# A change to a kernel

A Trainium2 kernel in raw Bass. Each change is traced through the code before it is run; then its result is given, and at the end why.

## The inputs

From the reference program:

~~~python
D_MODEL = 1024
BATCH = 1
SEQ = 256
DEPTH = 2
CHUNK = 64
HEAD_DIM = 64
N_Q_HEADS = 8
N_KV_HEADS = 2
ATTN_WIDTH = N_Q_HEADS * HEAD_DIM
KV_WIDTH = N_KV_HEADS * HEAD_DIM
WINDOW = 128
WINDOW_CHUNKS = WINDOW // CHUNK
ROPE_DIM = HEAD_DIM // 4
ROPE_THETA = 500000.0
CONV_WIDTH = D_MODEL // 2
CONV_KERNEL = 31
SSM_WIDTH = D_MODEL // 2
SSM_GROUP = 16
SSM_GROUPS = SSM_WIDTH // SSM_GROUP
SSM_STATE = 64
N_BRANCH = 3
D_FF = -(-8 * D_MODEL // (3 * 256)) * 256
EPS = 1e-6
DT_MIN = 1e-3
DT_MAX = 1e-1
NEG_INF = -1e30
OFF_K = ATTN_WIDTH
OFF_V = OFF_K + KV_WIDTH
OFF_CA = OFF_V + KV_WIDTH
OFF_CB = OFF_CA + CONV_WIDTH
OFF_SU = OFF_CB + CONV_WIDTH
OFF_G = OFF_SU + SSM_WIDTH
IN_WIDTH = OFF_G + N_BRANCH * D_MODEL
kernel_name = "hybrid_swa_conformer_s5_adaln_trunk"
~~~

The reference program's inputs, by name, type and shape:

~~~text
x: float32 [1, 256, 1024]
c: float32 [1, 1024]
positions: int32 [1, 256]
w_mod: float32 [2, 1024, 6144]
b_mod: float32 [2, 6144]
norm1_g: float32 [2, 1024]
w_in: float32 [2, 1024, 5376]
attn_sinks: float32 [2, 8]
w_attn_o: float32 [2, 512, 1024]
conv_dw_w: float32 [2, 31, 512]
conv_dw_b: float32 [2, 512]
conv_ln_g: float32 [2, 512]
conv_ln_b: float32 [2, 512]
conv_pw_w: float32 [2, 512, 1024]
ssm_a_re: float32 [2, 32, 64]
ssm_a_im: float32 [2, 32, 64]
ssm_log_dt: float32 [2, 32]
ssm_b_re: float32 [2, 32, 64, 16]
ssm_b_im: float32 [2, 32, 64, 16]
ssm_c_re: float32 [2, 32, 16, 64]
ssm_c_im: float32 [2, 32, 16, 64]
ssm_d: float32 [2, 512]
ssm_glu_a: float32 [2, 512, 1024]
ssm_glu_b: float32 [2, 512, 1024]
w_out: float32 [2, 1024, 1024]
norm2_g: float32 [2, 1024]
w_ffn_in: float32 [2, 1024, 5632]
w_ffn_out: float32 [2, 2816, 1024]
final_norm_g: float32 [1024]
~~~

## The kernel

This version passes the check below. Parts that the changes do not touch are left out, as marked.

~~~python
from contextlib import ExitStack
import numpy as np
import concourse.bass as bass
from concourse import mybir
ALU = mybir.AluOpType
ACT = mybir.ActivationFunctionType
F32 = mybir.dt.float32
F32R = mybir.dt.float32r
I32 = mybir.dt.int32
AX_X = mybir.AxisListType.X
P = 128
D = 1024
T = 256
DEPTH = 2
DK = D // P
# ... lines 16 to 18 left out
CHUNK = 64
# ... lines 20 to 23 left out
CT = CW // P
ST = 16
# ... lines 26 to 30 left out
ROPE_DIM = 16
# ... lines 32 to 41 left out
R_BMOD, R_N1, R_N2, R_DWB, R_LNG, R_LNB, R_D, R_ARE, R_AIM, R_FIN, R_C = 0, 48, 56, 64, 68, 72, 76, 80, 96, 112, 120
M_SH1, M_SC1, M_G1, M_SH2, M_SC2, M_G2 = 0, 8, 16, 24, 32, 40
def block_names():
# ... lines 45 to 49 left out
    for n in range(FK // 2):
        names += [("fg", n), ("fu", n)]
        if n:
            names += [("fo", n - 1)]
    return names + [("fo", FK // 2 - 1)]
# ... lines 55 to 66 stand in the diff
CONV_NORM_AT = 17
MOD_AT = {5 + n: (1, n) for n in range(DK)} | {14 + n: (2, n) for n in range(DK)}
NEXT_MOD_AT = {AT[("fg", 1)] + 3 * n: (0, n) for n in range(DK)}
# ... lines 70 to 75 stand in the diff
def lo_engine(i):
    return "pool" if NAMES[i][0] not in ("wo", "fg", "fu", "fo") else "dve"
# ... lines 78 to 90 left out
    count, slot_of, landed, after = [0] * N_RAW, {}, {}, {}
# ... lines 92 to 105 left out
UNIT_OF = [(l, i, n) for l in range(DEPTH) for i in range(NB) if NAMES[i][0] != "fo" for n in range(N_UNITS.get(NAMES[i][0], 1))]
# ... lines 107 to 109 left out
        self.sem, self.n = sem, 0
# ... lines 111 to 114 left out
def trunk(nc, A, out):
    with ExitStack() as ctx:
        def sb(name, shape, dt=F32):
            return ctx.enter_context(nc.sbuf_tensor(name, shape, dt))
        def sem(name):
            return ctx.enter_context(nc.semaphore(name))
        bank = [ctx.enter_context(nc.psum_tensor(f"bank{n}", [P, 512], F32)) for n in range(8)]
        b_mod, b_y = bank[2], bank[3]
        b_bu = [bank[4], bank[5]]
        b_s, b_t = bank[6], bank[7]
# ... lines 125 to 129 left out
        hhi = sb("hhi", [P, DK, T], F32R)
        hlo = sb("hlo", [P, DK, T], F32R)
# ... lines 132 to 137 left out
        prod = [sb(f"prod{n}", [P, 4, T]) for n in range(2)]
        u_ssm = sb("u_ssm", [P, CT, T])
# ... lines 140 to 143 left out
        kT = sb("kT", [P, T])
        vv = sb("vv", [P, 3, P])
        rtmp = m[:, 0:2, :]
        pr = h[:, 4:6, :].rearrange("p a b -> p (a b)").rearrange("p (t k) -> p t k", t=4)
# ... lines 148 to 154 stand in the diff
        iota = sb("iota", [P, T])
        ident = sb("ident", [P, P])
        ones = sb("ones", [P, P])
        rot = sb("rot", [P, P])
        consts = sb("consts", [P, 16])
# ... lines 160 to 163 left out
        vec = [sb(f"vec{l}", [P, P]) for l in range(DEPTH)]
# ... lines 165 to 167 left out
        modv = sb("modv", [P, 48])
        scale1 = sb("scale1", [P, DK])
        scale2 = sb("scale2", [P, DK])
# ... lines 171 to 176 left out
        bt = uc_flat[:, 0:512].rearrange("p (a s i) -> p a s i", a=2, i=GROUP)
        bsrc = uc_flat[:, 512:1024].rearrange("p (s i) -> p s i", i=2 * GROUP)
# ... lines 179 to 184 stand in the diff
        esink = sb("esink", [P, 4])
        rden = sb("rden", [P, 4])
        posi = modrow[:, 0:T].bitcast(I32)
        s_const, s_const2, s_bc, s_x = sem("const_landed"), sem("late_const_landed"), sem("bc_landed"), sem("x_landed")
        s_rows = [sem(f"rows_landed{l}") for l in range(DEPTH)]
        s_land = [sem(f"raw_landed{n}") for n in range(N_RAW)]
        s_hi, s_unit, s_modused = sem("hi_ready"), sem("unit_ready"), sem("mod_weights_used")
        s_lo = {"pool": sem("lo_ready_pool"), "dve": sem("lo_ready_dve")}
        s_dve, s_act = sem("dve_step"), sem("act_step")
        s_out = sem("out_stored")
        ldt_spread, vec_tr, vec_cp, x_tr, x_cp, silu_c, c_ready = (
            sem(n) for n in "ldt_spread vec_tr vec_cp x_tr x_cp silu_c c_ready".split())
        mod_row, mod_tr, mod_ready = (
# ... lines 198 to 207 stand in the diff
            sem(n) for n in "sigb_ready uc_ready conv_ready csum_ready mean_ready cent_ready csq_ready cvar_ready cstd_ready cnorm_ready csilu_ready c_hi c_lo".split())
        gate_ready, ao_read, cp_read, glsig_ready, gl_read, gl_done = (
            sem(n) for n in "gate_ready ao_read cp_read glsig_ready gl_read gl_done".split())
        x_mid, x_next, silu_ready, act_ready, act_hi, act_lo, ffn_sum = (
            sem(n) for n in "x_mid x_next silu_ready act_ready act_hi act_lo ffn_sum".split())
        prep_exp, prep_ang, prep_mag, prep_arg, prep_sin, bc_src, bc_tr, bc_cp = (
            sem(n) for n in "prep_exp prep_ang prep_mag prep_arg prep_sin bc_src bc_tr bc_cp".split())
        rope_ang, rope_sin, rope_tab, tab_ang, tab_sin, tab_ready = (
            sem(n) for n in "rope_ang rope_sin rope_tab tab_ang tab_sin tab_ready".split())
        fin_ready, fin_tr, fin_cp = (
            sem(n) for n in "fin_ready fin_tr fin_cp".split())
# ... lines 219 to 223 left out
        def _(sp):
            sp.dma_start(ident[:, :], A["c_ident"]).then_inc(s_const, 16)
            sp.dma_start(consts[:, :], A["c_small"]).then_inc(s_const, 16)
# ... lines 227 to 298 left out
        def _(pe):
            mm = nc.tensor.matmul
            def hi_lo(o, w_hi, w_lo, a_hi, a_lo, start, stop):
                mm(o, w_hi, a_hi, start=start, stop=False, skip_group_check=True)
                mm(o, w_hi, a_lo, start=False, stop=False, skip_group_check=True)
                return mm(o, w_lo, a_hi, start=False, stop=stop, skip_group_check=True)
            def unit_bank(l, i, n=0):
                b = l * BANKS + BANK0[i] + n
                if b >= 2:
                    pl, pi, pn = UNIT_OF[b - 2]
# ... lines 309 to 315 stand in the diff
                        "glb": (glsig_ready, 4 * pl + 2 * kn + pn + 1), "gla": (gl_read, 4 * pl + 2 * kn + pn + 1),
                        "wo": (x_mid, 4 * pl + kn + 1), "fg": (silu_ready, NF * pl + kn + 1), "fu": (act_ready, NF * pl + kn + 1),
                    }[kind]
                    pe.wait_ge(done, value)
                return bank[b % 2]
            def mod_block(l, ng, k):
# ... lines 322 to 325 left out
                elif k == 0:
                    pe.wait_ge(mod_ready, MOD_NO[item] // DK)
# ... lines 328 to 336 left out
            def mean_square(n):
                if n == 0:
                    pe.wait_ge(s_const2, 16 * 5)
                elif n % 2:
                    pe.wait_ge(y_used, n + 1)
# ... lines 342 to 375 stand in the diff
                    o = (b_s, b_t, b_s)[c]
                    if c == 2:
                        pe.wait_ge(rope_ready, 3 * l + 1)
                    for j in range(2 if c < 2 else 1):
# ... lines 380 to 385 stand in the diff
                p = slice(g * HEAD, (g + 1) * HEAD)
                if r == 0:
                    pe.wait_ge(rope_ready, 3 * l + 3)
                else:
                    pe.wait_ge(ex_ready, n)
                for t in range(4):
# ... lines 392 to 394 left out
                    else:
                        for c in range(2):
                            last = mm(o[c * CHUNK:(c + 1) * CHUNK, :], qT[p, t, P + c * CHUNK:P + (c + 1) * CHUNK],
                                      kT[p, CHUNK * (c + 1):CHUNK * (c + 1) + KEYS], start=(t == 0), stop=(t == 3), skip_group_check=True)
                last.then_inc(sc_ready, 1)
            def probs_t(l, r):
# ... lines 401 to 407 stand in the diff
                    last = nc.tensor.transpose(b_t[:, t * P:(t + 1) * P], pr[:, t, :], ident[:, :])
                last.then_inc(pt_ready, 1)
            def attend(l, r):
                n = 4 * l + r
# ... lines 412 to 419 stand in the diff
                else:
                    for c in range(2):
                        last = mm(o[:, :, c * CHUNK:(c + 1) * CHUNK], vv[:, 1 + c, p], pT[:, :, c * CHUNK:(c + 1) * CHUNK],
# ... lines 423 to 432 left out
            def bc_transposes(l, n):
                pe.wait_ge(bc_src, 4 * l + n + 1)
# ... lines 435 to 441 stand in the diff
                last.then_inc(bc_tr, 1)
            def main_block(l, i, mid):
                kind, n = NAMES[i]
                mi = l * NB + i
                W, V = whi[mi % N_HI], wlo[mi % N_LO]
                pe.wait_ge(s_lo[lo_engine(i)], LO_NO[(l, i)] + 1)
# ... lines 448 to 466 stand in the diff
                        pe.wait_ge({"ao": at_lo, "cp": c_lo, "glb": ys_lo}[kind], {"ao": 4 * (l + 1), "cp": l + 1, "glb": l + 1}[kind])
                    for half in range(2):
                        o = unit_bank(l, i, half)
# ... lines 470 to 473 left out
                        last.then_inc(s_unit, 1)
# ... lines 475 to 492 left out
                else:
# ... lines 494 to 500 left out
                    last.then_inc(s_unit, 1)
            pe.wait_ge(s_const, 32)
            for l in range(DEPTH):
# ... lines 504 to 512 left out
                if l == 0:
                    pe.wait_ge(s_x, 32)
                    for k in range(DK):
                        for j in range(2):
                            last = nc.tensor.transpose(bank[4 + k // 2][:, (k % 2) * T + j * P:(k % 2) * T + (j + 1) * P],
                                                       h[:, 4 * j + k // 2, (k % 2) * P:(k % 2 + 1) * P], ident[:, :])
                        if k % 2:
# ... lines 520 to 530 stand in the diff
                        mod_columns(n)
# ... lines 532 to 535 left out
                    if i - 1 in ATTN_AT:
# ... lines 537 to 560 stand in the diff
        @block.gpsimd
        def _(pool):
            for l in range(DEPTH):
                for i in range(NB):
# ... lines 565 to 568 left out
                    if mi >= N_LO:
                        pool.wait_ge(s_unit, used(mi - N_LO))
                    nc.gpsimd.tensor_tensor(wlo[mi % N_LO][:, :], raw[SLOT[("main", l, i)]][:, :], whi[mi % N_HI][:, :].bitcast(F32),
                                            ALU.subtract).then_inc(s_lo["pool"], 1)
        @block.scalar
        def _(act):
            step = Steps(s_act)
            fn = nc.scalar.activation
            def halves(ap):
                return ap.rearrange("p (c t) -> p c t", c=2)
            def hi(mi):
# ... lines 580 to 583 left out
                if mi >= N_HI:
                    act.wait_ge(s_unit, used(mi - N_HI))
                fn(whi[mi % N_HI][:, :], raw[SLOT[item]][:, :], ACT.Copy).then_inc(s_hi, 1)
            def unit(l, i, n=0):
# ... lines 588 to 608 stand in the diff
                    act.wait_ge(mod_tr, n)
                fn(modrow[:, :], b_mod[:, :], ACT.Copy).then_inc(mod_row, 1)
            def prep(l):
                fn(small[:, 0, :], ldv[l][:, :], ACT.Exp).then_inc(prep_exp, 1)
                act.wait_ge(prep_ang, l + 1)
                fn(small[:, 3, :], small[:, 2, :], ACT.Exp).then_inc(prep_mag, 1)
                act.wait_ge(prep_arg, l + 1)
                fn(small[:, 6, :], small[:, 5, :], ACT.Sin)
                fn(small[:, 7, :], small[:, 5, :], ACT.Sin, scale=0.5).then_inc(prep_sin, 1)
            def bc_copy(l, n):
                act.wait_ge(bc_tr, 4 * l + n + 1)
                src = b_y[:, :].rearrange("p (c s) -> p c s", c=CT)
                if n < 2:
                    fn(bl[:, n], src, ACT.Copy).then_inc(bc_cp, 1)
                elif n == 2:
                    fn(cl[:, 0], src, ACT.Copy)
                    fn(cl[:, 1], src, ACT.Copy, scale=-1.0).then_inc(bc_cp, 1)
                else:
                    fn(cl[:, 2], src, ACT.Copy, scale=-1.0).then_inc(bc_cp, 1)
            def table(l, n):
                q = slice(4 * n, 4 * n + 4)
                act.wait_ge(tab_ang, 4 * l + n + 1)
                fn(stab[:, q, :], m[:, :, :], ACT.Sin, scale=2 * PI_LOW)
                fn(ctab[:, q, :], m[:, :, :], ACT.Sin, scale=PI_LOW).then_inc(tab_sin, 1)
# ... lines 633 to 653 left out
            def conv_silu(l):
                act.wait_ge(cvar_ready, l + 1)
                fn(mean[:, :], b_t[:, T:2 * T], ACT.Sqrt, bias=consts[:, 7:8], scale=1.0 / CW).then_inc(cstd_ready, 1)
# ... lines 657 to 661 left out
                act.wait_ge(s_unit, used(l * NB + AT[("ao", 1)]))
                fn(bhi[:, :, :], yc[:, :, :], ACT.Copy).then_inc(c_hi, 1)
            def ssm_hi(l):
                act.wait_ge(y_used, 2 * (l + 1))
                act.wait_ge(s_unit, used(l * NB + AT[("cp", 1)]))
                fn(bhi[:, :, :], ys[:, :, :], ACT.Copy).then_inc(ys_hi, 1)
            def post(l, i):
                kind, n = NAMES[i]
                two = slice(2 * n, 2 * n + 2)
                if kind == "su":
                    fn(u_ssm[:, two, :], halves(unit(l, i)), ACT.Copy).then_inc(u_ready, 1)
# ... lines 673 to 679 stand in the diff
                    fn(tmp[:, :, :], halves(unit(l, i)), ACT.Sigmoid).then_inc(sigb_ready, 1)
                elif kind in ("ga", "gc", "gs"):
                    b = unit(l, i)
                    if kind != "ga":
                        act.wait_ge(ao_read if kind == "gc" else cp_read, 4 * l + n + 1)
                    fn(gate[:, two, :], halves(b), ACT.Sigmoid).then_inc(gate_ready, 1)
                elif kind == "glb":
                    for half in range(2):
                        b = unit(l, i, half)
                        if n:
                            act.wait_ge(gl_read, 4 * l + half + 1)
                        fn(prod[half][:, 0:2, :], halves(b), ACT.Sigmoid).then_inc(glsig_ready, 1)
                elif kind == "fg":
# ... lines 693 to 696 left out
                    fn(gate[:, a:a + 2, :], halves(b), ACT.Silu).then_inc(silu_ready, 1)
                elif kind == "fu":
                    act.wait_ge(act_ready, l * NF + n + 1)
                    if n >= 2:
                        act.wait_ge(s_unit, used(l * NB + AT[("fo", n - 2)]))
                    a = 2 * (n % 2)
                    fn(bhi[:, a:a + 2, :], gate[:, a:a + 2, :], ACT.Copy).then_inc(act_hi, 1)
            act.wait_ge(vec_cp, 1)
            fn(cact[:, :], vec[0][:, R_C:R_C + DK], ACT.Silu).then_inc(silu_c, 1)
            for n in range(4):
                act.wait_ge(x_tr, n + 1)
                fn(x[:, 2 * n:2 * n + 2, :], halves(bank[4 + n][:, :]), ACT.Copy).then_inc(x_cp, 1)
# ... lines 709 to 712 left out
                bc_copy(0, n)
# ... lines 714 to 725 stand in the diff
                    for n in mod_ends_at(l, i):
# ... lines 727 to 733 left out
                    if i == CONV_NORM_AT:
                        conv_mean(l)
                    if i == CONV_NORM_AT + 1:
                        conv_silu(l)
                    if i == AT[("gs", 3)]:
                        ssm_hi(l)
                    if l + 1 < DEPTH:
                        if i == PREP_AT:
                            prep(l + 1)
                        if i - 1 in BC_AT:
# ... lines 744 to 758 stand in the diff
                    act.wait_ge(stat_ready, 2 * DEPTH + 1)
                fn(h[:, 2 * n:2 * n + 2, :], halves(bank[4 + n][:, :]), ACT.Copy).then_inc(fin_cp, 1)
        @block.vector
        def _(dve):
            step = Steps(s_dve)
            V = nc.vector
            def then(ins):
                dve.wait_ge(s_dve, step(ins))
            def bcast(ap, n):
                return ap.rearrange("p (a o) -> p a o", o=1).to_broadcast([ap.shape[0], ap.shape[1], n])
            def rows4(ap, n):
                return ap.rearrange("p (o t) -> p o t", o=1).to_broadcast([P, n, T])
# ... lines 771 to 780 left out
            def unit(l, i, n=0):
                dve.wait_ge(s_unit, l * UNITS + UNIT0[i] + n + 1)
                return bank[(l * BANKS + BANK0[i] + n) % 2][:, :]
# ... lines 784 to 845 left out
            def table(l, n):
                k = prod[0][:, :, :]
                if l or n:
                    dve.wait_ge(tab_sin, 4 * l + n)
                then(V.tensor_tensor(m[:, :, :], rows4(iota[:, :], 4), bcast(small[:, 9, 4 * n:4 * n + 4], T), ALU.mult))
                then(V.tensor_scalar(k, m[:, :, :], ROUND, None, ALU.add))
                then(V.tensor_scalar(k, k, ROUND, None, ALU.subtract))
                V.tensor_tensor(m[:, :, :], m[:, :, :], k, ALU.subtract).then_inc(tab_ang, 1)
            def table_cos(l, n):
                q = slice(4 * n, 4 * n + 4)
                dve.wait_ge(tab_sin, 4 * l + n + 1)
                then(V.tensor_tensor(ctab[:, q, :], ctab[:, q, :], ctab[:, q, :], ALU.mult))
                then(V.tensor_scalar(ctab[:, q, :], ctab[:, q, :], -2.0, 1.0, ALU.mult, ALU.add))
            def mod_vectors(l, ng):
# ... lines 860 to 862 left out
                V.tensor_tensor(modv[:, c0:c0 + 16].rearrange("p (q j) -> p j q", q=4), b_mod[:, 0:16].rearrange("p (j q) -> p j q", q=4),
                                vec[l][:, c0:c0 + 16].rearrange("p (q j) -> p j q", q=4), ALU.add).then_inc(mod_ready, 1)
                dve.wait_ge(mod_ready, n + 1)
# ... lines 866 to 886 stand in the diff
                    w = 2 if c < 2 else 1
                    src = halves((b_s, b_t, b_s)[c][:, :])[:, 0:w, :]
                    q = qT[:, 2 * c:2 * c + 2, :] if c < 2 else kT[:, :].rearrange("p (o t) -> p o t", o=1)
                    step(V.tensor_tensor(rtmp[:, 0:w, :], src, rows4(sinr[:, :], w), ALU.mult))
# ... lines 891 to 896 stand in the diff
                sk = sink[:, l, 4 * g:4 * g + 4]
# ... lines 898 to 916 left out
            def ssm(l, t):
                n = l * ST + t
                cs, sn = rows4(ctab[:, t, :], 2), rows4(stab[:, t, :], 2)
                r = small[:, 3, t:t + 1].to_broadcast([P, T])
                pd = prod[t % 2]
                dve.wait_ge(bu_ready, n + 1)
                bu = halves(b_bu[t % 2][:, :])
                step(V.tensor_tensor(m[:, 0:2, :], bu, cs, ALU.mult))
                V.tensor_tensor(m[:, 2:4, :], bu, sn, ALU.mult).then_inc(bu_used, 1)
                dve.wait_ge(bu_used, n + 1)
                step(V.tensor_tensor(m[:, 0, :], m[:, 0, :], m[:, 3, :], ALU.add))
                step(V.tensor_tensor(m[:, 1, :], m[:, 1, :], m[:, 2, :], ALU.subtract))
                dve.wait_ge(s_dve, step.n - 1)
                step(V.tensor_tensor_scan(m[:, 0, :], r, m[:, 0, :], 0.0, ALU.mult, ALU.add))
                dve.wait_ge(s_dve, step.n - 1)
                then(V.tensor_tensor_scan(m[:, 1, :], r, m[:, 1, :], 0.0, ALU.mult, ALU.add))
                if n >= 2:
                    dve.wait_ge(y_ready, n - 1)
                V.tensor_tensor(pd[:, 0:2, :], m[:, 0:2, :], cs, ALU.mult)
                V.tensor_tensor(pd[:, 2:4, :], m[:, 0:2, :], sn, ALU.mult).then_inc(prod_ready, 1)
                dve.wait_ge(prod_ready, n + 1)
            def ssm_y(l, half):
                n = 2 * l + half
                dve.wait_ge(y_ready, 8 * (n + 1))
                for c in range(2):
                    k = 2 * half + c
                    last = V.scalar_tensor_tensor(out=ys[:, k, :], in0=u_ssm[:, k, :], scalar=vec[l][:, R_D + k:R_D + k + 1],
                                                  in1=b_y[:, c * T:(c + 1) * T], op0=ALU.mult, op1=ALU.add)
                last.then_inc(y_used, 1)
            def conv(l, pair, seg):
                for k in range(8 * seg, min(8 * seg + 8, TAPS)):
                    for c in (2 * pair, 2 * pair + 1):
# ... lines 949 to 951 left out
                        else:
                            dve.wait_ge(s_dve, step.n - 1)
# ... lines 954 to 958 left out
            def conv_center(l):
                dve.wait_ge(mean_ready, l + 1)
                V.tensor_tensor(yc[:, :, :], yc[:, :, :], rows4(mean[:, :], 4), ALU.subtract).then_inc(cent_ready, 1)
            def conv_norm(l):
                dve.wait_ge(cstd_ready, l + 1)
                then(V.reciprocal(mean[:, :], mean[:, :]))
                V.tensor_tensor(yc[:, :, :], yc[:, :, :], rows4(mean[:, :], 4), ALU.mult).then_inc(cnorm_ready, 1)
                dve.wait_ge(c_hi, l + 1)
                V.tensor_tensor(blo[:, :, :], yc[:, :, :], bhi[:, :, :].bitcast(F32), ALU.subtract).then_inc(c_lo, 1)
            def ssm_lo(l):
                dve.wait_ge(ys_hi, l + 1)
# ... lines 970 to 978 stand in the diff
                    dve.wait_ge(uc_ready, 2 * l + n + 1)
                elif kind in ("ao", "cp", "gla"):
                    for half in range(2):
# ... lines 982 to 985 left out
                        if half == 0 and n == 0:
                            dve.wait_ge(gate_ready, 12 * l + {"ao": 4, "cp": 8, "gla": 12}[kind])
                        if kind == "ao":
                            V.tensor_tensor(h[:, q, :], b, gate[:, q, :], ALU.mult).then_inc(ao_read, 1)
                        elif kind == "cp":
                            V.tensor_tensor(tmp[:, :, :], b, gate[:, q, :], ALU.mult).then_inc(cp_read, 1)
                            dve.wait_ge(cp_read, v)
                            then(V.tensor_tensor(h[:, q, :], h[:, q, :], tmp[:, :, :], ALU.add))
                        else:
                            dve.wait_ge(glsig_ready, v)
# ... lines 996 to 1007 stand in the diff
                        k = 2 * n + c
                        last = V.scalar_tensor_tensor(out=x[:, k, :], in0=b[:, c * T:(c + 1) * T], scalar=modv[:, M_G1 + k:M_G1 + k + 1],
                                                      in1=x[:, k, :], op0=ALU.mult, op1=ALU.add)
                    last.then_inc(x_mid, 1)
                elif kind == "fu":
# ... lines 1013 to 1018 left out
                    V.tensor_tensor(blo[:, a, :], gate[:, a, :], bhi[:, a, :].bitcast(F32), ALU.subtract).then_inc(act_lo, 1)
                elif kind == "fo" and n == NF - 1:
                    for k in range(DK):
                        if k % 2 == 0:
                            if k < DK - 2:
                                dve.wait_ge(ffn_sum, 3 * l + k // 2 + 1)
                            else:
                                dve.wait_ge(s_unit, used(l * NB + i))
                        last = V.scalar_tensor_tensor(out=x[:, k, :], in0=bank[4 + k // 2][:, (k % 2) * T:(k % 2 + 1) * T],
                                                      scalar=modv[:, M_G2 + k:M_G2 + k + 1], in1=x[:, k, :], op0=ALU.mult, op1=ALU.add)
                        if k % 2:
                            last.then_inc(x_next, 1)
# ... lines 1031 to 1044 left out
            then(V.tensor_copy(tmp[:, 1, :], posi))
            then(V.tensor_scalar(tmp[:, 1, :], tmp[:, 1, :], consts[:, 6:7], None, ALU.mult))
            reduce_angle(tmp[:, 0, :], tmp[:, 1, :], rtmp[:, 0, :]).then_inc(rope_ang, 1)
# ... lines 1048 to 1059 stand in the diff
                    for n in mod_ends_at(l, i - 1):
                        mod_vectors(*divmod(n, 3))
                    if i == AT[("cb", 0)]:
                        then(V.memset(uc[:, :, 0:PAD], 0.0))
                    if i == ROPE_AT:
# ... lines 1065 to 1077 stand in the diff
                        conv(l, *CONV_AT[i])
                    if i == CONV_NORM_AT:
                        conv_center(l)
                    if i == CONV_NORM_AT + 1:
                        conv_norm(l)
                    if i == AT[("gs", 3)]:
                        ssm_lo(l)
                    if l + 1 < DEPTH:
                        if i == PREP_AT:
                            prep(l + 1)
                        if i in BC_AT:
                            bc_source(l + 1, BC_AT[i])
# ... lines 1090 to 1113 stand in the diff
def constants():
    p = np.arange(P)
# ... lines 1116 to 1119 left out
    half = ROPE_DIM // 2
# ... lines 1121 to 1141 left out
~~~

## The check

Each version is built for the chip and then run in the instruction-level simulator with its race detector on. The run must end, and the outputs must be finite and agree with the reference within bounds. A version can fail by a data race, a semaphore race, a deadlock, NaN or inf, wrong values, a read of memory that it has not written, or a refusal by the build. The simulator fills memory that was never written with NaN and refuses most reads of bytes that still belong to an earlier tile.

## Change 1, to the kernel above

~~~diff
--- before.py
+++ after.py
@@ -55,12 +55,16 @@
 NAMES = block_names()
 NB = len(NAMES)
 AT = {name: i for i, name in enumerate(NAMES)}
-N_UNITS = {"kv": 2, "ao": 2, "cp": 2, "gla": 2, "glb": 2}
+N_UNITS = {"ao": 2, "cp": 2, "gla": 2, "glb": 2}
 UNIT0 = [sum(N_UNITS.get(NAMES[j][0], 1) for j in range(i)) for i in range(NB + 1)]
 BANK0 = [sum(N_UNITS.get(NAMES[j][0], 1) for j in range(i) if NAMES[j][0] != "fo") for i in range(NB + 1)]
 UNITS, BANKS = UNIT0[NB], BANK0[NB]
 NF = FK // 2
-SSM_AT = {2: [0, 1], 3: [2, 3], 4: [4, 5], 5: [6, 7], 6: [8, 9], 7: [10], 8: [11], 17: [12], 18: [13], 19: [14], 20: [15]}
+SSM_PAIRS = [2, 4, 6, 8, 17, 19, 21, 23]
+SSM_IN_AT = {i: n for n, i in enumerate(SSM_PAIRS)}
+SSM_OUT_AT = {i + 2: n for n, i in enumerate(SSM_PAIRS)}
+SSM_AT = {i + c: 2 * n + c for n, i in enumerate(SSM_PAIRS) for c in range(2)}
+H_PER_LAYER, H0 = 2 * DK + 4, {"su": 0, "wo": DK, "fg": DK + 4}
 ROPE_AT = AT[("cb", 0)] + 1
 ATTN_AT = {7: 0, 8: 1, 9: 2, 10: 3}
 CONV_AT = {9 + n: (n // 4, n % 4) for n in range(8)}
@@ -70,6 +74,7 @@
 PREP_AT = AT[("fg", 1)]
 BC_AT = {PREP_AT + 1 + 2 * n: n for n in range(4)}
 TABLE_AT = {AT[("fg", 5 + n)]: n for n in range(4)}
+FIRST_TABLE_AT = {0: 2, 1: 3}
 N_LOADS = {"q": 4, "ao": 2}
 N_RAW, N_HI, N_LO = 4, 3, 2
 AHEAD = 2
@@ -148,7 +153,7 @@
         pT = h[:, 6:8, :].rearrange("p a b -> p (a b)").rearrange("p (t k) -> p t k", t=4)
         tmp = sb("tmp", [P, 2, T])
         rinv = sb("rinv", [P, T])
-        mean = rinv
+        vT = mean = rinv
         modrow = sb("modrow", [P, 512])
         cosr = sb("cosr", [P, T])
         sinr = sb("sinr", [P, T])
@@ -179,6 +184,7 @@
         csrc = prod[1][:, 2:4, :].rearrange("p a b -> p (a b)").rearrange("p (c n) -> p c n", c=CT)
         bl = sb("bl", [P, 2, CT, P])
         cl = sb("cl", [P, 3, CT, P])
+        rt = sb("rt", [P, 2])
         mx = sb("mx", [P, 4])
         nmx = sb("nmx", [P, 4])
         den = sb("den", [P, 4])
@@ -198,10 +204,11 @@
             sem(n) for n in "mod_row mod_tr mod_ready".split())
         sq_ready, stat_ready, rms_ready, h_ready, hhi_ready, hlo_ready = (
             sem(n) for n in "sq_ready stat_ready rms_ready h_ready hhi_ready hlo_ready".split())
+        diag_ready, rinv_ready = sem("diag_ready"), sem("rinv_ready")
         u_ready, bu_ready, bu_used, prod_ready, y_ready, y_used, ys_hi, ys_lo = (
             sem(n) for n in "u_ready bu_ready bu_used prod_ready y_ready y_used ys_hi ys_lo".split())
-        qk_ready, rot_ready, rope_ready, v_ready = (
-            sem(n) for n in "qk_ready rot_ready rope_ready v_ready".split())
+        qk_ready, rot_ready, rope_ready, vt_ready, v_ready = (
+            sem(n) for n in "qk_ready rot_ready rope_ready vt_ready v_ready".split())
         sc_ready, mx_ready, ex_ready, pr_ready, pt_ready, pt_copied, pv_ready, at_hi, at_lo = (
             sem(n) for n in "sc_ready mx_ready ex_ready pr_ready pt_ready pt_copied pv_ready at_hi at_lo".split())
         sigb_ready, uc_ready, conv_ready, csum_ready, mean_ready, cent_ready, csq_ready, cvar_ready, cstd_ready, cnorm_ready, csilu_ready, c_hi, c_lo = (
@@ -309,7 +316,7 @@
                     kind, kn = NAMES[pi]
                     done, value = {
                         "su": (u_ready, 2 * pl + kn + 1), "q": (qk_ready, 3 * pl + kn + 1),
-                        "kv": (qk_ready, 3 * pl + 3) if pn == 0 else (v_ready, pl + 1),
+                        "kv": (qk_ready, 3 * pl + 3),
                         "cb": (sigb_ready, 2 * pl + kn + 1), "ca": (uc_ready, 2 * pl + kn + 1),
                         "ga": (gate_ready, 12 * pl + kn + 1), "gc": (gate_ready, 12 * pl + 5 + kn), "gs": (gate_ready, 12 * pl + 9 + kn),
                         "ao": (ao_read, 4 * pl + 2 * kn + pn + 1), "cp": (cp_read, 4 * pl + 2 * kn + pn + 1),
@@ -342,34 +349,42 @@
                 elif n < 2 * DEPTH:
                     pe.wait_ge(bc_cp, 4 * (n // 2 + 1))
                 for k in range(DK):
-                    if k % 4 == 0:
-                        pe.wait_ge(sq_ready, 2 * n + k // 4 + 1)
-                    last = mm(b_y[:, 0:T], ones[:, :], h[:, k, :], start=(k == 0), stop=(k == DK - 1))
+                    if k % 2 == 0:
+                        pe.wait_ge(sq_ready, 4 * n + k // 2 + 1)
+                    for j in range(2):
+                        last = mm(b_y[:, j:j + 1], h[:, k, j * P:(j + 1) * P], ones[:, 0:1], start=(k == 0 and j == 0), stop=(k == DK - 1), skip_group_check=True)
                 last.then_inc(stat_ready, 1)
-            def ssm_in(l, t):
-                n = l * ST + t
-                pe.wait_ge(u_ready, 2 * l + t // 8 + 1)
-                if t == 0:
+            def spread(n):
+                pe.wait_ge(diag_ready, n + 1)
+                mm(b_y[:, T:2 * T], ones[:, :], rinv[:, :], start=True, stop=True, skip_group_check=True).then_inc(rinv_ready, 1)
+            def ssm_in(l, pair):
+                n = l * ST + 2 * pair
+                pe.wait_ge(u_ready, 2 * l + pair // 4 + 1)
+                if pair == 0:
                     pe.wait_ge(bc_cp, 4 * (l + 1))
-                if n >= 2:
-                    pe.wait_ge(bu_used, n - 1)
-                r = 32 * (t % 4)
+                if n:
+                    pe.wait_ge(bu_used, n)
                 for c in range(2):
-                    last = mm(b_bu[t % 2][:, c * T:(c + 1) * T], bl[r:r + 32, c, t // 4, :], u_ssm[r:r + 32, t // 4, :], start=True, stop=True)
-                last.then_inc(bu_ready, 1)
-            def ssm_out(l, t):
-                n = l * ST + t
-                pe.wait_ge(prod_ready, n + 1)
-                if t % 8 == 0 and n:
+                    for t in (2 * pair, 2 * pair + 1):
+                        r = 32 * (t % 4)
+                        last = mm(b_bu[t % 2][:, c * T:(c + 1) * T], bl[r:r + 32, c, t // 4, :], u_ssm[r:r + 32, t // 4, :], start=True, stop=True)
+                        if c == 1:
+                            last.then_inc(bu_ready, 1)
+            def ssm_out(l, pair):
+                n = l * ST + 2 * pair
+                pe.wait_ge(prod_ready, n + 2)
+                if n and pair % 4 == 0:
                     pe.wait_ge(y_used, n // 8)
-                if t == 0:
-                    pe.wait_ge(rms_ready, 2 * l + 1)
-                r = 32 * (t % 4)
-                half = (t // 4) % 2
+                if pair == 0:
+                    pe.wait_ge(h_ready, H_PER_LAYER * l + DK)
                 for c, w in enumerate((0, 2, 2, 1)):
-                    last = mm(b_y[r:r + 32, half * T:(half + 1) * T], cl[:, w, t // 4, r:r + 32], prod[t % 2][:, c, :],
-                              start=(c == 0), stop=(c == 3), skip_group_check=True)
-                last.then_inc(y_ready, 1)
+                    for t in (2 * pair, 2 * pair + 1):
+                        r = 32 * (t % 4)
+                        half = (t // 4) % 2
+                        last = mm(b_y[r:r + 32, half * T:(half + 1) * T], cl[:, w, t // 4, r:r + 32], prod[t % 2][:, c, :],
+                                  start=(c == 0), stop=(c == 3), skip_group_check=True)
+                        if c == 3:
+                            last.then_inc(y_ready, 1)
             def rotate(l):
                 pe.wait_ge(qk_ready, 3 * l + 3)
                 for c in range(3):
@@ -380,6 +395,10 @@
                         src = qT[:, 2 * c + j, :] if c < 2 else kT[:, :]
                         last = mm(o[:, j * T:(j + 1) * T], rot[:, :], src, start=(j == 0), stop=True, skip_group_check=True)
                     last.then_inc(rot_ready, 1)
+                pe.wait_ge(rope_ready, 3 * l + 2)
+                for c, t0 in enumerate((0, CHUNK, P)):
+                    last = nc.tensor.transpose(b_t[:, c * P:(c + 1) * P], vT[:, t0:t0 + P], ident[:, :])
+                last.then_inc(vt_ready, 1)
             def scores(l, r):
                 n = 4 * l + r
                 j, g = divmod(r, 2)
@@ -401,7 +420,7 @@
                 n = 4 * l + r
                 pe.wait_ge(pr_ready, n + 1)
                 if r == 0:
-                    pe.wait_ge(rope_ready, 3 * l + 2)
+                    pe.wait_ge(v_ready, l + 1)
                 else:
                     pe.wait_ge(at_lo, n)
                 for t in range(4):
@@ -412,8 +431,6 @@
                 j, g = divmod(r, 2)
                 p = slice(g * HEAD, (g + 1) * HEAD)
                 pe.wait_ge(pt_copied, n + 1)
-                if r == 0:
-                    pe.wait_ge(v_ready, l + 1)
                 o = b_t[p, :].rearrange("p (t q) -> p t q", t=4)
                 if j == 0:
                     last = mm(o, vv[:, 0, p], pT[:, :, :], start=True, stop=True)
@@ -435,7 +452,10 @@
                 if n:
                     pe.wait_ge(bc_cp, 4 * l + n)
                 else:
-                    pe.wait_ge(rms_ready, 2 * l if l else 1)
+                    if l:
+                        pe.wait_ge(h_ready, H_PER_LAYER * l)
+                    else:
+                        pe.wait_ge(rms_ready, 1)
                 for c in range(CT):
                     src = bsrc[:, 4 * c:4 * c + 4, :].rearrange("p a b -> p (a b)") if n < 2 else csrc[:, c, :]
                     last = nc.tensor.transpose(b_y[:, c * P:(c + 1) * P], src, ident[:, :])
@@ -448,19 +468,13 @@
                 w8 = [w[:, :].rearrange("p (k n) -> p k n", k=DK) for w in (W, V)]
                 w4 = [w[:, :].rearrange("p (k n) -> p k n", k=4) for w in (W, V)]
                 if n == 0 and kind in ("su", "wo", "fg"):
-                    pe.wait_ge(hlo_ready, 2 * (3 * l + {"su": 0, "wo": 1, "fg": 2}[kind]) + 2)
-                if kind == "kv":
                     o = unit_bank(l, i)
                     for k in range(DK):
-                        last = hi_lo(o[:, 0:T], w8[0][:, k, 0:P], w8[1][:, k, 0:P], hhi[:, k, :], hlo[:, k, :], k == 0, k == DK - 1)
-                    last.then_inc(s_unit, 1)
-                    mid()
-                    o = unit_bank(l, i, 1)
-                    for c in range(3):
-                        t0 = CHUNK * c if c < 2 else P
-                        for k in range(DK):
-                            last = hi_lo(o[:, c * P:(c + 1) * P], hhi[:, k, t0:t0 + P], hlo[:, k, t0:t0 + P],
-                                         w8[0][:, k, P:2 * P], w8[1][:, k, P:2 * P], k == 0, k == DK - 1)
+                        done = H_PER_LAYER * l + H0[kind] + (k // 2 if kind == "wo" else k) + 1
+                        pe.wait_ge(hlo_ready, done)
+                        for c in range(2):
+                            last = hi_lo(o[:, c * T:(c + 1) * T], w8[0][:, k, c * P:(c + 1) * P], w8[1][:, k, c * P:(c + 1) * P], hhi[:, k, :], hlo[:, k, :],
+                                         k == 0 and c == 0, k == DK - 1)
                     last.then_inc(s_unit, 1)
                 elif kind in ("ao", "cp", "gla", "glb"):
                     if n == 0 and kind != "gla":
@@ -520,11 +534,12 @@
                             last.then_inc(x_tr, 1)
             pe.wait_ge(vec_cp, DEPTH)
             mean_square(0)
-            for n in range(4):
-                bc_transposes(0, n)
             for k in range(DK):
                 mod_block(0, 0, k)
+                if k >= 4:
+                    bc_transposes(0, k - 4)
             mod_columns(0)
+            spread(0)
             for l in range(DEPTH):
                 for i in range(NB):
                     for n in mod_ends_at(l, i - 1):
@@ -537,24 +552,26 @@
                         probs_t(l, ATTN_AT[i - 1])
                     if i in ATTN_AT:
                         scores(l, ATTN_AT[i])
-                    for t in SSM_AT.get(i - 1, []):
-                        ssm_out(l, t)
-                    for t in SSM_AT.get(i, []):
-                        ssm_in(l, t)
+                    if i in SSM_OUT_AT:
+                        ssm_out(l, SSM_OUT_AT[i])
+                    if i in SSM_IN_AT:
+                        ssm_in(l, SSM_IN_AT[i])
                     if i in (CONV_NORM_AT, CONV_NORM_AT + 1):
                         conv_stat(l, i - CONV_NORM_AT)
                     if l + 1 < DEPTH and i - 1 in BC_AT:
                         bc_transposes(l + 1, BC_AT[i - 1])
                     if NAMES[i] == ("fg", 0):
                         mean_square(2 * l + 1)
+                        spread(2 * l + 1)
                     def mid():
                         if i - 1 in ATTN_AT:
                             attend(l, ATTN_AT[i - 1])
                     main_block(l, i, mid)
                 mean_square(2 * l + 2)
+                spread(2 * l + 2)
             for j in range(2):
                 for k in range(DK):
-                    pe.wait_ge(fin_ready, k // 4 + 1)
+                    pe.wait_ge(fin_ready, k + 1)
                     last = nc.tensor.transpose(bank[4 + 2 * j + k // 4][:, (k % 4) * P:(k % 4 + 1) * P], x[:, k, j * P:(j + 1) * P], ident[:, :])
                     if k % 4 == 3:
                         last.then_inc(fin_tr, 1)
@@ -588,21 +605,24 @@
                 act.wait_ge(s_unit, l * UNITS + UNIT0[i] + n + 1)
                 return bank[(l * BANKS + BANK0[i] + n) % 2][:, :]
             def norm(n):
-                for c in range(2):
+                for c in range(4):
                     if n == 0:
                         act.wait_ge(x_cp, 4)
                     elif n % 2:
-                        act.wait_ge(x_mid, 4 * (n // 2) + 4)
-                        act.wait_ge(hlo_ready, 2 * (3 * (n // 2) + 1) + 2)
+                        act.wait_ge(x_mid, 4 * (n // 2) + c + 1)
+                        act.wait_ge(hlo_ready, H_PER_LAYER * (n // 2) + H0["fg"])
                     else:
-                        act.wait_ge(x_next, 4 * (n // 2 - 1) + 2 * c + 2)
-                    fn(h[:, 4 * c:4 * c + 4, :], x[:, 4 * c:4 * c + 4, :], ACT.Square).then_inc(sq_ready, 1)
+                        act.wait_ge(x_next, 4 * (n // 2 - 1) + c + 1)
+                    fn(h[:, 2 * c:2 * c + 2, :], x[:, 2 * c:2 * c + 2, :], ACT.Square).then_inc(sq_ready, 1)
                 act.wait_ge(stat_ready, n + 1)
-                fn(rinv[:, :], b_y[:, 0:T], ACT.Sqrt, bias=consts[:, 7:8], scale=1.0 / D).then_inc(rms_ready, 1)
-            def h_hi(n):
-                for c in range(2):
-                    act.wait_ge(h_ready, 2 * n + c + 1)
-                    fn(hhi[:, 4 * c:4 * c + 4, :], h[:, 4 * c:4 * c + 4, :], ACT.Copy).then_inc(hhi_ready, 1)
+                fn(rt[:, :], b_y[:, 0:2], ACT.Sqrt, bias=consts[:, 7:8], scale=1.0 / D).then_inc(rms_ready, 1)
+            def norm_hi(l, kind, shift):
+                for k in range(DK):
+                    act.wait_ge(h_ready, H_PER_LAYER * l + H0[kind] + k + 1)
+                    fn(hhi[:, k, :], h[:, k, :], ACT.Identity, bias=modv[:, shift + k:shift + k + 1]).then_inc(hhi_ready, 1)
+            def mix_hi(l, c):
+                act.wait_ge(h_ready, H_PER_LAYER * l + H0["wo"] + c + 1)
+                fn(hhi[:, 2 * c:2 * c + 2, :], h[:, 2 * c:2 * c + 2, :], ACT.Copy).then_inc(hhi_ready, 1)
             def mod_copy(n):
                 act.wait_ge(s_modused, DK * (n + 1))
                 if n:
@@ -673,7 +693,9 @@
                 elif kind == "q":
                     fn(qT[:, two, :], halves(unit(l, i)), ACT.Copy).then_inc(qk_ready, 1)
                 elif kind == "kv":
-                    fn(kT[:, :], unit(l, i)[:, 0:T], ACT.Copy).then_inc(qk_ready, 1)
+                    b = unit(l, i)
+                    fn(kT[:, :], b[:, 0:T], ACT.Copy)
+                    fn(vT[:, :], b[:, T:2 * T], ACT.Copy).then_inc(qk_ready, 1)
                 elif kind == "cb":
                     if 2 * l + n:
                         act.wait_ge(uc_ready, 2 * l + n)
@@ -714,12 +736,12 @@
             act.wait_ge(rope_ang, 1)
             fn(sinr[:, :], tmp[:, 0, :], ACT.Sin)
             fn(cosr[:, :], tmp[:, 0, :], ACT.Sin, scale=0.5).then_inc(rope_sin, 1)
-            for n in range(4):
+            for n in range(2):
                 table(0, n)
             mod_copy(0)
             for mi in range(AHEAD):
                 hi(mi)
-            h_hi(0)
+            norm_hi(0, "su", M_SH1)
             for l in range(DEPTH):
                 for i in range(NB):
                     hi(l * NB + i + AHEAD)
@@ -744,15 +766,18 @@
                             bc_copy(l + 1, BC_AT[i - 1])
                         if i in TABLE_AT:
                             table(l + 1, TABLE_AT[i])
+                    if l == 0 and i in FIRST_TABLE_AT:
+                        table(0, FIRST_TABLE_AT[i])
                     post(l, i)
-                    if NAMES[i] == ("gla", 1):
-                        h_hi(3 * l + 1)
+                    if NAMES[i][0] == "gla":
+                        for half in range(2):
+                            mix_hi(l, 2 * NAMES[i][1] + half)
                     if NAMES[i] == ("wo", 3):
                         norm(2 * l + 1)
-                        h_hi(3 * l + 2)
+                        norm_hi(l, "fg", M_SH2)
                 norm(2 * l + 2)
                 if l + 1 < DEPTH:
-                    h_hi(3 * l + 3)
+                    norm_hi(l + 1, "su", M_SH1)
             for n in range(4):
                 act.wait_ge(fin_tr, n + 1)
                 if n == 0:
@@ -866,21 +891,29 @@
                 if ng != 1:
                     s, m0, r0 = (scale1, M_SC1, R_N1) if ng == 0 else (scale2, M_SC2, R_N2)
                     then(V.scalar_tensor_tensor(out=s[:, :], in0=modv[:, m0:m0 + DK], scalar=1.0, in1=vec[l][:, r0:r0 + DK], op0=ALU.add, op1=ALU.mult))
-            def norm(n, s, shift):
+            def norm_root(n):
                 dve.wait_ge(rms_ready, n + 1)
-                then(V.reciprocal(rinv[:, :], rinv[:, :]))
-                for c in range(2):
-                    step(V.tensor_tensor(h[:, 4 * c:4 * c + 4, :], x[:, 4 * c:4 * c + 4, :], rows4(rinv[:, :], 4), ALU.mult))
-                for c in range(2):
-                    dve.wait_ge(s_dve, step.n - 1 + c)
-                    for k in range(4 * c, 4 * c + 4):
-                        last = V.tensor_scalar(h[:, k, :], h[:, k, :], s[:, k:k + 1], modv[:, shift + k:shift + k + 1], ALU.mult, ALU.add)
-                    last.then_inc(h_ready, 1)
-            def h_lo(n):
-                for c in range(2):
-                    dve.wait_ge(hhi_ready, 2 * n + c + 1)
-                    q = slice(4 * c, 4 * c + 4)
-                    V.tensor_tensor(hlo[:, q, :], h[:, q, :], hhi[:, q, :].bitcast(F32), ALU.subtract).then_inc(hlo_ready, 1)
+                then(V.reciprocal(rt[:, :], rt[:, :]))
+                for j in range(2):
+                    last = V.tensor_scalar(rinv[:, j * P:(j + 1) * P], ident[:, :], rt[:, j:j + 1], None, ALU.mult)
+                last.then_inc(diag_ready, 1)
+                dve.wait_ge(rinv_ready, n + 1)
+            def norm(l, kind, n, s, shift):
+                norm_root(n)
+                h0 = H_PER_LAYER * l + H0[kind]
+                for k in range(DK + 2):
+                    if k < DK:
+                        V.scalar_tensor_tensor(out=h[:, k, :], in0=x[:, k, :], scalar=s[:, k:k + 1], in1=b_y[:, T:2 * T],
+                                               op0=ALU.mult, op1=ALU.mult).then_inc(h_ready, 1)
+                    if k >= 2:
+                        j = k - 2
+                        dve.wait_ge(hhi_ready, h0 + j + 1)
+                        V.scalar_tensor_tensor(out=hlo[:, j, :], in0=h[:, j, :], scalar=modv[:, shift + j:shift + j + 1], in1=hhi[:, j, :].bitcast(F32),
+                                               op0=ALU.add, op1=ALU.subtract).then_inc(hlo_ready, 1)
+            def mix_lo(l, c):
+                dve.wait_ge(hhi_ready, H_PER_LAYER * l + H0["wo"] + c + 1)
+                q = slice(2 * c, 2 * c + 2)
+                V.tensor_tensor(hlo[:, q, :], h[:, q, :], hhi[:, q, :].bitcast(F32), ALU.subtract).then_inc(hlo_ready, 1)
             def rope(l):
                 for c in range(3):
                     dve.wait_ge(rot_ready, 3 * l + c + 1)
@@ -891,6 +924,8 @@
                     then(V.tensor_tensor(q, q, rows4(cosr[:, :], w), ALU.mult))
                     V.tensor_tensor(q, q, rtmp[:, 0:w, :], ALU.add).then_inc(rope_ready, 1)
                     dve.wait_ge(rope_ready, 3 * l + c + 1)
+                dve.wait_ge(vt_ready, l + 1)
+                V.tensor_copy(vv[:, :, :], b_t[:, 0:3 * P].rearrange("p (c d) -> p c d", c=3)).then_inc(v_ready, 1)
             def softmax_max(l, r):
                 n = 4 * l + r
                 j, g = divmod(r, 2)
@@ -970,9 +1005,7 @@
                 V.tensor_tensor(blo[:, :, :], ys[:, :, :], bhi[:, :, :].bitcast(F32), ALU.subtract).then_inc(ys_lo, 1)
             def post(l, i):
                 kind, n = NAMES[i]
-                if kind == "kv":
-                    V.tensor_copy(vv[:, :, :], unit(l, i, 1)[:, 0:3 * P].rearrange("p (c d) -> p c d", c=3)).then_inc(v_ready, 1)
-                elif kind == "ca":
+                if kind == "ca":
                     b = unit(l, i)
                     dve.wait_ge(sigb_ready, 2 * l + n + 1)
                     V.tensor_tensor(uc[:, 2 * n:2 * n + 2, PAD:PAD + T], halves(b), tmp[:, :, :], ALU.mult).then_inc(uc_ready, 1)
@@ -996,12 +1029,9 @@
                             V.tensor_tensor(tmp[:, :, :], b, prod[half][:, 0:2, :], ALU.mult).then_inc(gl_read, 1)
                             dve.wait_ge(gl_read, v)
                             then(V.tensor_tensor(tmp[:, :, :], tmp[:, :, :], gate[:, q, :], ALU.mult))
-                            last = V.tensor_tensor(h[:, q, :], h[:, q, :], tmp[:, :, :], ALU.add)
-                            if half:
-                                last.then_inc(h_ready, 1)
-                                dve.wait_ge(h_ready, 2 * (3 * l + 1) + n + 1)
-                            else:
-                                then(last)
+                            V.tensor_tensor(h[:, q, :], h[:, q, :], tmp[:, :, :], ALU.add).then_inc(h_ready, 1)
+                            dve.wait_ge(h_ready, H_PER_LAYER * l + H0["wo"] + 2 * n + half + 1)
+                            mix_lo(l, 2 * n + half)
                 elif kind == "wo":
                     b = unit(l, i)
                     for c in range(2):
@@ -1048,12 +1078,11 @@
             dve.wait_ge(rope_sin, 1)
             then(V.tensor_tensor(cosr[:, :], cosr[:, :], cosr[:, :], ALU.mult))
             then(V.tensor_scalar(cosr[:, :], cosr[:, :], -2.0, 1.0, ALU.mult, ALU.add))
-            for n in range(4):
+            for n in range(2):
                 table(0, n)
                 table_cos(0, n)
             mod_vectors(0, 0)
-            norm(0, scale1, M_SH1)
-            h_lo(0)
+            norm(0, "su", 0, scale1, M_SH1)
             for l in range(DEPTH):
                 for i in range(NB):
                     lo(l * NB + i + AHEAD)
@@ -1065,13 +1094,12 @@
                         rope(l)
                     if i in ATTN_AT:
                         softmax_max(l, ATTN_AT[i])
-                    for t in SSM_AT.get(i - 1, []):
-                        if t % 8 == 7:
-                            ssm_y(l, t // 8)
+                    if i in SSM_OUT_AT and SSM_OUT_AT[i] % 4 == 3:
+                        ssm_y(l, SSM_OUT_AT[i] // 4)
                     if i - 1 in ATTN_AT:
                         att_lo(l, ATTN_AT[i - 1])
-                    for t in SSM_AT.get(i, []):
-                        ssm(l, t)
+                    if i in SSM_AT:
+                        ssm(l, SSM_AT[i])
                     if i in ATTN_AT:
                         softmax_norm(l, ATTN_AT[i])
                     if i in CONV_AT:
@@ -1090,24 +1118,18 @@
                         if i in TABLE_AT:
                             table(l + 1, TABLE_AT[i])
                             table_cos(l + 1, TABLE_AT[i])
+                    if l == 0 and i in FIRST_TABLE_AT:
+                        table(0, FIRST_TABLE_AT[i])
+                        table_cos(0, FIRST_TABLE_AT[i])
                     post(l, i)
-                    if NAMES[i] == ("gla", 1):
-                        h_lo(3 * l + 1)
-                    if i + 1 < NB and NAMES[i] == ("wo", 3):
-                        norm(2 * l + 1, scale2, M_SH2)
-                        h_lo(3 * l + 2)
+                    if NAMES[i] == ("wo", 3):
+                        norm(l, "fg", 2 * l + 1, scale2, M_SH2)
                 if l + 1 < DEPTH:
-                    norm(2 * l + 2, scale1, M_SH1)
-                    h_lo(3 * l + 3)
-            dve.wait_ge(rms_ready, 2 * DEPTH + 1)
-            then(V.reciprocal(rinv[:, :], rinv[:, :]))
-            for c in range(2):
-                step(V.tensor_tensor(x[:, 4 * c:4 * c + 4, :], x[:, 4 * c:4 * c + 4, :], rows4(rinv[:, :], 4), ALU.mult))
-            for c in range(2):
-                dve.wait_ge(s_dve, step.n - 1 + c)
-                for k in range(4 * c, 4 * c + 4):
-                    last = V.tensor_scalar(x[:, k, :], x[:, k, :], vec[0][:, R_FIN + k:R_FIN + k + 1], None, ALU.mult)
-                last.then_inc(fin_ready, 1)
+                    norm(l + 1, "su", 2 * l + 2, scale1, M_SH1)
+            norm_root(2 * DEPTH)
+            for k in range(DK):
+                V.scalar_tensor_tensor(out=x[:, k, :], in0=x[:, k, :], scalar=vec[0][:, R_FIN + k:R_FIN + k + 1], in1=b_y[:, T:2 * T],
+                                       op0=ALU.mult, op1=ALU.mult).then_inc(fin_ready, 1)
 _INS = ("x", "c", "positions", "w_mod", "b_mod", "norm1_g", "w_in", "attn_sinks", "w_attn_o", "conv_dw_w", "conv_dw_b",
         "conv_ln_g", "conv_ln_b", "conv_pw_w", "ssm_a_re", "ssm_a_im", "ssm_log_dt", "ssm_b_re", "ssm_b_im", "ssm_c_re",
         "ssm_c_im", "ssm_d", "ssm_glu_a", "ssm_glu_b", "w_out", "norm2_g", "w_ffn_in", "w_ffn_out", "final_norm_g")
~~~

### Trace

1. Hunks in order.
- Constants: `kv` becomes one unit. `SSM_AT` is rebuilt from `SSM_PAIRS`, with `SSM_IN_AT`, `SSM_OUT_AT`, `H_PER_LAYER`, `H0` and `FIRST_TABLE_AT`.
- Buffers and semaphores: `vT` aliases `rinv`; `rt`, `diag_ready`, `rinv_ready` and `vt_ready` are new.
- PE: `unit_bank` for kv; `mean_square` into two columns of `b_y`; `spread`; paired `ssm_in` and `ssm_out`; V transposes in `rotate`; the `v_ready` wait moves to `probs_t`; `bc_transposes` waits change; su/wo/fg first blocks wait per tile; bc transposes interleave with mod blocks; `fin_ready` counts per tile.
- ACT: `norm` in quarters, `norm_hi`, `mix_hi`, the kv copy to `vT`, tables split.
- DVE: `norm_root`, `norm`, `mix_lo`, the `vv` copy in `rope`, `ssm_y` keyed by `SSM_OUT_AT`, one `ssm` per block, tables split, final norm.

2. `mean_square`: does the group for column 1 lose its sum? Only `k == 0 and j == 0` starts, which clears the bank's bits. Column 1 then finds its bit clear and overwrites, and later k accumulate. The Trainium skill's PSUM page gives exactly this idiom for two groups with disjoint columns. The lhsT is `h[:, k, j*P:(j+1)*P]` (K=128, M=128) and rhs is `ones[:, 0:1]`, so the output is [128,1] per token half. It is sound.

3. `spread(0)` writes `b_y[:, T:2*T]`. Could `bc_copy(0, 3)` on ACT still be reading that bank? PE runs `mod_columns(0)` first. `mod_copy(0)`, with `.then_inc(mod_row, 1)`, stands after the bc copies in ACT's FIFO, and DVE reaches `diag_ready` only after `mod_vectors(0, 0)`, which needs those columns. The wait lines inside `mod_columns` are left out; DVE's chain through `b_mod` still depends on that row. No fault shows.

4. Readers of the spread half: DVE's eight `h_ready` increments follow each read of `b_y[:, T:2*T]`. The next writer after a su norm is `ssm_out` pair 0, which waits `H_PER_LAYER * l + DK`: 8 for l=0, 28 for l=1. After an fg norm it is `bc_transposes(1, 0)`, waiting 20 = 8+4+8. After the last fg norm it is `mean_square(4)`, which waits `sq_ready`, itself behind `x_next` from DVE. All are ordered.

5. `norm`/`norm_hi`: `h` = x·s·rinv, `hhi` = rounded h+shift, and `hlo` = (h+shift)−hhi. DVE at k=2 waits `hhi_ready` h0+1, which ACT gives after `h_ready` h0+1. At k=8 and 9 the last two are closed. No cycle appears. `su` block 0 then waits `hlo_ready` 1..8, matching the increments.

6. V path: `vT` is written before the increment `qk_ready` 3l+3, which PE awaits. The transposes reuse `b_t` after `rope_ready` 3l+2, by which time DVE has read c=1 from it. `v_ready` holds `probs_t` off `b_t` until the copy to `vv` is done. The diagonal in `rinv` was consumed by `spread` long before. Sound.

7. Tables: at i=0 DVE runs `table(0, 2)`, awaiting `tab_sin` 2, and at i=1 `table(0, 3)`, awaiting 3. ACT mirrors this. `ssm` first touches `m` at i=2, after `table_cos` awaited 4. t=8 first reads table 2 at i=17. Closed.

8. Paired SSM on PE: `ssm_in` pair 1 (n=2) at i=4 waits `bu_used` 2, given by t=0 and t=1 at i=2 and 3. Row tiles r=0 and r=32 write banks 4 and 5 separately, so the row-tile collision of the skill's PSUM page does not arise. `ssm_out` interleaves two groups in different quadrants, which the page calls independent. DVE's t=2 at i=4 waits `y_ready` 1; PE runs `ssm_out(l, 0)` at the same i=4, needing only `prod_ready` 2. Good.

9. Now the end of the SSM. `SSM_PAIRS` ends 17, 19, 21, 23, so t=14 runs at i=23 and t=15 at i=24. `SSM_OUT_AT` maps 10 to pair 3 and 25 to pair 7. DVE calls `ssm_y(l, 1)` under `if i in SSM_OUT_AT and SSM_OUT_AT[i] % 4 == 3`, therefore at i=25. Formerly t=15 ran at 20 and `ssm_y` at 21. Who needs the second `y_used`? `ssm_hi` has `act.wait_ge(y_used, 2 * (l + 1))`, and is called at `i == AT[("gs", 3)]`; `ssm_lo` on DVE is called at that same i and waits `ys_hi`.

10. Where is `("gs", 3)`? `block_names` is left out in part, but the counts are printed. `u_ready` gives two su, `qk_ready` 3 per layer gives two q and one kv, and `sigb_ready` and `uc_ready` give two cb and two ca. `gate_ready` 12 per layer gives four each of ga, gc, gs; `ao_read` and `cp_read`, 4 per layer with two halves, give two ao and two cp. Those kinds total 2+2+1+2+2+4+2+4+2+4 = 25. The remaining kinds are glb, gla, wo, fg, fu, fo.

11. Could one of the remaining kinds precede gs 3 and push it to 25 or beyond? PE's first glb waits `ys_lo` l+1. ACT's `post` of glb waits that unit, so a glb before gs 3 would block ACT before `ssm_hi` ever ran. The gla post needs `gate_ready` 12l+12 and `glsig_ready`, wo needs the mixed `h`, and the FFN follows `("wo", 3)`. So `AT[("gs", 3)]` is at most 24.

12. Run i = `AT[("gs", 3)]`, taken as 24, in layer 0. ACT reaches `ssm_hi(0)`: `y_used` stands at 1 from i=10, and 2 is required, so it stops. DVE runs `ssm(0, 15)`, then reaches `ssm_lo(0)`: `dve.wait_ge(ys_hi, 1)`. `ys_hi` comes only from `ssm_hi`. DVE's `ssm_y(0, 1)`, the only printed increment that could take `y_used` to 2, stands in iteration 25 behind that wait. PE can run pair 7 and raise `y_ready` to 16, but DVE is not there to use it. ACT waits for DVE and DVE waits for ACT, and a smaller index makes the same cycle earlier.

13. Remaining places: `mix_hi` and `mix_lo` alternate per half with `h_ready` H0+2n+half+1, in step. `norm_root(4)` and `fin_ready` 1..8 match PE's `k + 1`. The new operands read at most one PSUM tensor each.

14. Weighing: no race was found before block 24 of layer 0. The ACT–DVE cycle over `y_used` and `ys_hi` holds on every schedule, because both waits sit in fixed program order. The forecast is a deadlock in layer 0, with bounded doubt from the unprinted block list.

Verdict before the run: it deadlocks (chance of passing: 5 in 100).

### Result

The version deadlocked.

~~~text
DeadlockException: Deadlock detected!
simulate(): machine quiescent with 8 timeline(s) still parked — deadlock:
  Core 0: DVE waits for ACT, ACT waits for DVE.
  Core 0: DVE is stuck at I-10058 (TensorTensor, kernel.py:1005): ys_hi (Sem142) is 0 and must be >= 1. ACT I-8499 (Activation, kernel.py:687) would add 1, but comes 1 instruction after I-8498, where ACT is stuck; 1 more instruction would add to it.
  Core 0: ACT is stuck at I-8498 (EventSemaphore, just before kernel.py:687): y_used (Sem141) is 1 and must be >= 2. DVE I-10061 (TensorScalarPtr, kernel.py:978) would add 1, but comes 2 instructions after I-10058, where DVE is stuck; 2 more instructions would add to it.
  Core 0: PE is stuck at I-2167 (EventSemaphore, just before kernel.py:309): ys_lo (Sem143) is 0 and must be >= 1. DVE I-10058 (TensorTensor, kernel.py:1005) would add 1, but DVE is stuck at it; 1 more instruction would add to it.
  Core 0: SP is stuck at I-212 (DMACopy, kernel.py:297): lo_ready_pool (Sem113) is 27 and must be >= 28. PL I-8149 (TensorTensor, kernel.py:588) would add 1, but comes 1 instruction after I-8148, where PL is stuck; 30 more instructions would add to it.
  Core 0: PL is stuck at I-8148 (EventSemaphore, just before kernel.py:588): hi_ready (Sem110) is 27 and must be >= 28. ACT I-8505 (Activation, kernel.py:603) would add 1, but comes 5 instructions after I-8498, where ACT is stuck; 104 more instructions would add to it.
~~~

## Trying a fix

Step 12 found it: ACT stands in `ssm_hi(0)` on `y_used` 1 of 2, DVE in `ssm_lo(0)` on `ys_hi` 0 of 1. Both calls must follow `ssm_y(0, 1)` at block 25; moving them to glb 0 keeps the paired schedule.

~~~diff
--- before.py
+++ after.py
@@ -758,5 +758,5 @@
                     if i == CONV_NORM_AT + 1:
                         conv_silu(l)
-                    if i == AT[("gs", 3)]:
+                    if i == AT[("glb", 0)]:
                         ssm_hi(l)
                     if l + 1 < DEPTH:
@@ -1109,5 +1109,5 @@
                     if i == CONV_NORM_AT + 1:
                         conv_norm(l)
-                    if i == AT[("gs", 3)]:
+                    if i == AT[("glb", 0)]:
                         ssm_lo(l)
                     if l + 1 < DEPTH:
~~~

With glb 0 likely at block 25, DVE runs `ssm_y(l, 1)` before `ssm_lo(l)` in that block. PE issues `ssm_out(l, 7)` before its first glb waits for `ys_lo`, and ACT runs `ssm_hi(l)` before the glb `post`, so the cycle opens. The glb, FFN and layer 1 code has not yet run in this version; its counts of `h_ready`, `hhi_ready` and `hlo_ready` agree. A pass is likely, with some risk of a hidden second fault. Chance of passing: 83 in 100.

The patched version passed the check.

The run confirms that the build finishes and agrees with the reference; the patched version was not run on a chip. The patch cures the cycle and keeps the paired schedule, giving up `ssm_hi` ahead of `gs` 3's sigmoid on ACT. The cause's "Both calls must follow" is too strong: only DVE's call blocked `ssm_y`, and ACT's likely could have stayed. Neither hunk was tested alone. No other printed place needs mending.

## Why change 1 failed

The deciding rule comes from the code: two waits in two in-order streams can never pass if the increment that each one needs lies behind the other wait. Before the change, `ssm_y` stood at block 21, ahead of `gs` 3, so DVE's increment stood ahead of its own wait on `ys_hi` in `ssm_lo`, and ACT's wait could pass. The Trainium skill's page on hangs lists unsatisfiable waits as a cause, so a chip would hang too (not run).

The trace in hindsight. The trace's forecast was right; step 12 decided it, on step 9's blocks.

Step 8 is false where it says pair 0 is "needing only `prod_ready` 2": `if pair == 0` adds `pe.wait_ge(h_ready, H_PER_LAYER * l + DK)`, 8 in layer 0. DVE gives those eight before its block 0, so this changes nothing. Step 4 holds for the bank and not for the spread half: pair 0 writes `b_y[:, 0:T]` and `mean_square(4)` writes two columns there, while pair 2 is the first to overwrite `b_y[:, T:2*T]` after a su norm. It comes later on PE, behind the same wait, so the order stands.

Steps 10 and 11 inferred the place of `gs` 3, since the block list is partly left out. The message fits block 24: `hi_ready` 27 is `AHEAD` 2 plus one `hi` for each of blocks 0 to 24. The pass of the patched version fits glb 0 at block 25, since an earlier block would have kept DVE's call ahead of `ssm_y`.

To carry over. When a schedule table moves a producer to a later block, compare its new index with the block of every hand-placed consumer, and check whether the producer's engine, ahead of that increment, waits for something that comes only behind a consumer's wait on it.
